# A change to a kernel

A Trainium2 kernel in raw Bass for eight cores. Each change is traced through the code before it is run; then its result is given, and at the end why.

## The inputs

From the reference program:

~~~python
D_MODEL = 1024
BATCH = 4
SEQ = 8192
DEPTH = 1
D_FF = 2816
D_CONV = D_MODEL // 2
D_POOL = D_MODEL - D_CONV
CONV_WIDTH = 31
POOL_WINDOWS = (2, 4, 8, 16)
N_POOL_GROUPS = len(POOL_WINDOWS)
POOL_GROUP = D_POOL // N_POOL_GROUPS
D_IN = 2 * D_CONV + D_POOL
RMS_EPS = 1e-6
LN_EPS = 1e-5
FFN_RES_WEIGHT = 0.5
def setup_inputs(seed: int = 0) -> dict:
    key = jax.random.key(seed)
    ks = jax.random.split(key, 24)
    f32 = jnp.float32
    def nrm(k, shape, fan_in):
        return jax.random.normal(k, shape, f32) * (fan_in ** -0.5)
    def gain(k, n):
        return 1.0 + 0.02 * jax.random.normal(k, (n,), f32)
    def bias(k, n):
        return 0.02 * jax.random.normal(k, (n,), f32)
    return {
        "x": jax.random.normal(ks[0], (BATCH, SEQ, D_MODEL), f32),
        "ffn1_norm": gain(ks[1], D_MODEL),
        "ffn1_w_gate": nrm(ks[2], (D_MODEL, D_FF), D_MODEL),
        "ffn1_w_up": nrm(ks[3], (D_MODEL, D_FF), D_MODEL),
        "ffn1_w_down": nrm(ks[4], (D_FF, D_MODEL), D_FF),
        "mix_norm": gain(ks[5], D_MODEL),
        "w_in": nrm(ks[6], (D_MODEL, D_IN), D_MODEL),
        "conv_dw": nrm(ks[7], (CONV_WIDTH, D_CONV), CONV_WIDTH),
        "conv_dw_b": bias(ks[8], D_CONV),
        "conv_ln_g": gain(ks[9], D_CONV),
        "conv_ln_b": bias(ks[10], D_CONV),
        "conv_pw": nrm(ks[11], (D_CONV, D_CONV), D_CONV),
        "pool_w": nrm(ks[12], (N_POOL_GROUPS, POOL_GROUP, POOL_GROUP), POOL_GROUP),
        "pool_scale": gain(ks[13], D_POOL),
        "w_out": nrm(ks[14], (D_CONV + D_POOL, D_MODEL), D_CONV + D_POOL),
        "ffn2_norm": gain(ks[15], D_MODEL),
        "ffn2_w_gate": nrm(ks[16], (D_MODEL, D_FF), D_MODEL),
        "ffn2_w_up": nrm(ks[17], (D_MODEL, D_FF), D_MODEL),
        "ffn2_w_down": nrm(ks[18], (D_FF, D_MODEL), D_FF),
        "final_norm": gain(ks[19], D_MODEL),
    }
~~~

## The kernel

This version passes the check below. Parts that the changes do not touch are left out, as marked.

~~~python
import numpy as np
import concourse.bass as bass
import concourse.mybir as mybir
from concourse.bass_utils import run_bass_kernel_spmd
F32 = mybir.dt.float32
BF16 = mybir.dt.bfloat16
AF = mybir.ActivationFunctionType
ALU = mybir.AluOpType
D_MODEL = 1024
D_FF = 2816
D_CONV = 512
CONV_W = 31
KC = 8
FCH = 11
CC = 4
HALO = 32
SUBW = 512
TT = 1024
NSLOT = 6
NBANK = 8
NBF = 4
NTMP = 3
NDG = 3
RMS_EPS = 1e-6
LN_EPS = 1e-5
V_FFN1, V_MIX, V_FFN2, V_FIN = 0, 8, 16, 24
V_NORM = (V_FFN1, V_MIX, V_FFN2, V_FIN)
V_CB, V_LNG, V_LNB, V_PSC = 32, 36, 40, 44
V_DW = 48
NV = V_DW + CC * CONV_W
A, B, H = 0, 1, 2
SUB_N = (SUBW, SUBW, HALO)
SUB_SL = (slice(HALO, HALO + SUBW), slice(HALO + SUBW, HALO + TT), slice(0, HALO))
NX = 3
NFIRST = 4
GROUPS = ((0, 4), (4, 4), (8, 3))
class Once:
    def __init__(self, eng):
        self.eng, self.got = eng, {}
    def wait_ge(self, s, v):
        if self.got.get(s.name, 0) < v:
            self.got[s.name] = v
            self.eng.wait_ge(s, v)
def schedule(nt):
    out = []
    early, late = [], []
    def flush(pending):
        out.extend(pending)
        pending.clear()
    def ffn(j, f, subs):
        for s in subs:
            for fc in range(8):
# ... lines 53 to 137 left out
    return out
def bank_table(steps):
    tab = {}
    turns = [0] * NBANK
    held = set()
    at = 0
    def give(lab, hold=False):
        nonlocal at
        while at in held:
            at = (at + 1) % NBANK
        tab[lab] = (at, turns[at])
        turns[at] += 1
        if hold:
            held.add(at)
        at = (at + 1) % NBANK
    for st in steps:
        kind = st[0]
# ... lines 155 to 170 left out
        elif kind in ("norm", "down", "p", "pw", "pool", "wo"):
            give(st)
    return tab
def weight_order(nt):
    out = []
    for j in range(nt):
# ... lines 177 to 198 left out
def build_program(nt=4):
    TOK = nt * TT
    nc = bass.Bass("TRN2", target_bir_lowering=False)
    def din(name, shape):
        return nc.dram_tensor(name, list(shape), F32, kind="ExternalInput").ap()
# ... lines 204 to 206 left out
    ident_d = din("ident", [128, 128])
    W = {}
# ... lines 209 to 213 left out
    W["conv_pw"] = din("conv_pw", [D_CONV, D_CONV])
    W["pool_w"] = din("pool_w", [4 * 128, 128])
    W["w_out"] = din("w_out", [D_MODEL, D_MODEL])
    outT_d = nc.dram_tensor("outT", [D_MODEL, TOK], F32, kind="ExternalOutput").ap()
    WCOLS = HALO + TT
    sb = nc.alloc_sbuf_tensor
    xbuf = [sb(f"x{i}_sb", [128, KC, SUBW], F32) for i in range(NX)]
    xhalo = sb("xh_sb", [128, KC, HALO], F32)
    hT = sb("hT_sb", [128, KC, WCOLS], BF16)
    actT = sb("actT_sb", [128, FCH, WCOLS], BF16)
    wring = [sb(f"wr{i}", [128, 8, 512], BF16) for i in range(NSLOT)]
    bfr = [sb(f"bfr{i}", [128, SUBW], BF16) for i in range(NBF)]
    tmpf = [sb(f"tmpf{i}", [128, SUBW], F32) for i in range(NTMP)]
    stt = [sb(f"stt{i}", [128, SUBW], F32) for i in range(2)]
    lnM = sb("lnM", [128, SUBW], F32)
    lnV = sb("lnV", [128, SUBW], F32)
    ubuf = [sb(f"ubuf{i}", [128, CC, HALO + SUBW], BF16) for i in range(2)]
    pbuf = [sb(f"pbuf{i}", [128, CC, 16 + SUBW], F32) for i in range(2)]
    psc = [sb(f"psc{i}", [128, 16 + SUBW], F32) for i in range(2)]
    flat = actT[:].rearrange("p k c -> p (k c)")
    convo = flat[:, 0:2 * CC * SUBW].bitcast(F32).rearrange("p (k c) -> p k c", k=CC)
    yb = flat[:, 2 * CC * SUBW:3 * CC * SUBW].rearrange("p (k c) -> p k c", k=CC)
    catT = flat[:, 3 * CC * SUBW:5 * CC * SUBW].rearrange("p (k c) -> p k c", k=2 * CC)
    mixed = [sb(f"mixed{i}", [128, SUBW], BF16) for i in range(2)]
    dgr = [sb(f"dgr{i}", [128, 8, 128], BF16) for i in range(NDG)]
    dgp = [sb(f"dgp{i}", [128, 8, 128], BF16) for i in range(NDG)]
    vecs = sb("vecs_sb", [128, NV], F32)
    wh = sb("wh_sb", [128, CC * CONV_W], F32)
    ones = sb("ones_sb", [128, 128], BF16)
    ident = sb("ident_sb", [128, 128], BF16)
    identf = sb("identf_sb", [128, 128], F32)
    epsc = sb("epsc_sb", [128, 2], F32)
    posb = sb("pos_sb", [128, 16], F32)
    rcnt = sb("rcnt_sb", [128, CC, 16], F32)
    fix = sb("fix_sb", [128, 16], F32)
    bank = [nc.alloc_psum_tensor(f"bank{i}", [128, SUBW], F32) for i in range(NBANK)]
    sem = nc.alloc_semaphore
    bank_full = [sem(f"bank_full{i}") for i in range(NBANK)]
    bank_free = [sem(f"bank_free{i}") for i in range(NBANK)]
    w_full = [sem(f"w_full{i}") for i in range(NSLOT)]
    w_first = [[sem(f"w_first{i}_{q}") for q in range(NFIRST)] for i in range(2)]
    x_in = [[sem(f"x_in{i}_{c}") for c in range(KC)] for i in range(NX)]
    xh_in = sem("xh_in")
    x_out = [[sem(f"x_out{i}_{c}") for c in range(KC)] for i in range(NX)]
    c_vecs, c_pos, c_ident = sem("c_vecs"), sem("c_pos"), sem("c_ident")
    const_ready = sem("const_ready")
    sq_done = sem("sq_done")
    sq_used = sem("sq_used")
    rstd_done = sem("rstd_done")
    h_done = sem("h_done")
    fin_done = sem("fin_done")
    dg_done = [sem("dgr_done"), sem("dgp_done")]
    dg_used = [sem("dgr_used"), sem("dgp_used")]
    hist_done = sem("hist_done")
    convo_done = sem("convo_done")
    lnmv_done = sem("lnmv_done")
    lnv_done = sem("lnv_done")
    lnr_done = sem("lnr_done")
    ln_t = sem("ln_t")
    y_done = sem("y_done")
    tree = sem("tree")
    mixed_done = sem("mixed_done")
    steps = schedule(nt)
    BANK = bank_table(steps)
    worder = weight_order(nt)
    WN = {w[0]: n for n, w in enumerate(worder)}
    norms = [st for st in steps if st[0] == "norm"]
    NORM = {st: i for i, st in enumerate(norms)}
    SQ = {}
    for st in steps:
        if st[0] in ("norm", "evac"):
            for c in range(8):
                SQ[st + (c,)] = len(SQ)
    sq_labels = list(SQ)
    SQ_USED = {}
    n_used = 0
    for lab in sq_labels:
        st, c = lab[:-1], lab[-1]
        if st[0] == "norm":
            closes = BANK[st] if c == 7 else None
        else:
            closes = BANK[(("s1", "s2")[c % 2],) + st[1:]] if c >= 6 else None
        if closes is None:
            n_used += 1
            SQ_USED[SQ[lab]] = (sq_used, n_used)
        else:
            SQ_USED[SQ[lab]] = (bank_full[closes[0]], closes[1] + 1)
    TMP = {}
    for st in steps:
        if st[0] in ("up", "ag"):
            TMP[st] = len(TMP)
        elif st[0] == "ln":
            for c in range(CC):
                TMP[st + (c,)] = len(TMP)
    tmp_labels = list(TMP)
    HN = {st: i for i, st in enumerate(st for st in norms if st[2] < 3)}
    FIN = {(st[1], st[3]): i for i, st in enumerate(st for st in norms if st[2] == 3)}
    LN = {(st[1], st[2]): i for i, st in enumerate(st for st in steps if st[0] == "ln")}
    HIST = {(st[1], st[2]): i for i, st in enumerate(st for st in steps if st[0] == "hist")}
    def full_of(lab):
        b, u = BANK[lab]
        return bank_full[b], u + 1
    def free_of(lab):
        b, u = BANK[lab]
        return bank_free[b], u + 1
    def tmp_free(k):
        lab = tmp_labels[k - NTMP]
        if lab[0] == "up":
            return free_of(("upm",) + lab[1:])
        if lab[0] == "ag":
            return free_of(("a",) + lab[1:])
        return y_done, LN[(lab[1], lab[2])] * CC + lab[3] + 1
    def h_label(j, n, s):
        return ("norm", j, n, s)
    def x_of(j, s):
        return xhalo if s == H else xbuf[(2 * j + s) % NX]
    def x_done(j, n, s, c):
        if n == 0:
            if s == H:
                return xh_in, 16
            return x_in[(2 * j + s) % NX][c], 16 * ((2 * j + s) // NX + 1)
        if n == 1:
            return free_of(("down", j, 0, s, 1, c))
        if n == 2:
            return free_of(("wo", j, s, c))
        return free_of(("down", j, 1, s, 1, c))
    def pe_program(t):
        need = Once(t)
        def open_bank(lab):
            b, u = BANK[lab]
            if u:
                need.wait_ge(bank_free[b], u)
            return bank[b], bank_full[b]
        def weights(key, fi=NFIRST - 1):
            n = WN[key]
            if n < 2:
                need.wait_ge(w_first[n][fi], 16)
            else:
                need.wait_ge(w_full[n % NSLOT], 16 * (n // NSLOT + (1 if n % NSLOT > 1 else 0)))
            return wring[n % NSLOT]
        need.wait_ge(const_ready, 4)
        dg_n = [0, 0]
        for st in steps:
            kind, j = st[0], st[1]
            if kind == "norm":
                n = SUB_N[st[3]]
                ps, full = open_bank(st)
                for c in range(KC):
                    q = SQ[st + (c,)]
                    need.wait_ge(sq_done, q + 1)
                    ins = t.matmul(ps[:, 0:n], lhsT=ones[:], rhs=bfr[q % NBF][:, 0:n], start=(c == 0), stop=(c == 7))
                    if c < 7:
                        ins.then_inc(sq_used, 1)
                    else:
                        ins.then_inc(full, 1)
            elif kind == "up":
                _, _, f, s, fc = st
                n, sl = SUB_N[s], SUB_SL[s]
                half, r = divmod(fc, FCH)
                g, fi = divmod(r, 4)
                for nm, key in (("gate", "g"), ("upm", "u")):
                    w = weights((key, j, f, half, g), fi)
                    ps, full = open_bank((nm,) + st[1:])
                    need.wait_ge(h_done, KC * (HN[h_label(j, 2 * f, s)] + 1))
                    for k in range(KC):
                        ins = t.matmul(ps[:, 0:n], lhsT=w[:, k, fi * 128:(fi + 1) * 128], rhs=hT[:, k, sl],
                                       start=(k == 0), stop=(k == KC - 1))
                    ins.then_inc(full, 1)
            elif kind == "down":
                _, _, f, s, half, dc = st
                n, sl = SUB_N[s], SUB_SL[s]
                dg, dl = divmod(dc, 4)
                w0 = weights(("d", j, f, half, dg, 0))
                w1 = weights(("d", j, f, half, dg, 1))
                ps, full = open_bank(st)
                need.wait_ge(*free_of(("upm", j, f, s, half * FCH + FCH - 1)))
                for fl in range(FCH):
                    w = w0 if fl < 8 else w1
                    ins = t.matmul(ps[:, 0:n], lhsT=w[:, fl % 8, dl * 128:(dl + 1) * 128], rhs=actT[:, fl, sl],
                                   start=(fl == 0), stop=(fl == FCH - 1))
                ins.then_inc(full, 1)
            elif kind == "ag":
                _, _, s, c = st
                n, sl = SUB_N[s], SUB_SL[s]
                for nm, key in (("a", "wa"), ("g", "wg")):
# ... lines 399 to 401 left out
                    for k in range(KC):
                        ins = t.matmul(ps[:, 0:n], lhsT=w[:, k, c * 128:(c + 1) * 128], rhs=hT[:, k, sl],
                                       start=(k == 0), stop=(k == KC - 1))
                    ins.then_inc(full, 1)
            elif kind == "p":
                _, _, s, c = st
# ... lines 408 to 410 left out
                for k in range(KC):
                    ins = t.matmul(ps[:, 0:n], lhsT=w[:, k, c * 128:(c + 1) * 128], rhs=hT[:, k, sl],
                                   start=(k == 0), stop=(k == KC - 1))
                ins.then_inc(full, 1)
            elif kind == "conv":
                _, _, s, c = st
# ... lines 417 to 426 left out
                for j0 in range(0, CONV_W, 8):
# ... lines 428 to 435 left out
                    if i < CONV_W - 1:
                        ins.then_inc(dg_used[own], 1)
                    else:
                        ins.then_inc(full, 1)
            elif kind == "evac":
                p1, full1 = open_bank(("s1",) + st[1:])
                p2, full2 = open_bank(("s2",) + st[1:])
                for c in range(2 * CC):
                    q = SQ[st + (c,)]
                    ps, full = (p1, full1) if c % 2 == 0 else (p2, full2)
                    need.wait_ge(sq_done, q + 1)
                    ins = t.matmul(ps[:], lhsT=ones[:], rhs=bfr[q % NBF][:], start=(c < 2), stop=(c >= 6))
                    if c < 6:
                        ins.then_inc(sq_used, 1)
                    else:
                        ins.then_inc(full, 1)
            elif kind == "pw":
                _, _, s, co = st
                w = weights(("pw", j))
                ps, full = open_bank(st)
                need.wait_ge(y_done, CC * (LN[(j, s)] + 1))
                for k in range(CC):
                    ins = t.matmul(ps[:], lhsT=w[:, k, co * 128:(co + 1) * 128], rhs=yb[:, k, :],
                                   start=(k == 0), stop=(k == CC - 1))
                ins.then_inc(full, 1)
            elif kind == "pool":
                _, _, s, g = st
                m = (2 * j + s) * CC + g
                w = weights(("pl", j))
                ps, full = open_bank(st)
                need.wait_ge(mixed_done, m + 1)
                t.matmul(ps[:], lhsT=w[:, g, 0:128], rhs=mixed[m % 2][:], start=True, stop=True).then_inc(full, 1)
            elif kind == "wo":
                _, _, s, dc = st
                w = weights(("wo", j, dc // 4))
                dl = dc % 4
                ps, full = open_bank(st)
                for co in range(CC):
                    need.wait_ge(*free_of(("pw", j, s, co)))
                for g in range(CC):
                    need.wait_ge(*free_of(("pool", j, s, g)))
                for k in range(2 * CC):
                    ins = t.matmul(ps[:], lhsT=w[:, k, dl * 128:(dl + 1) * 128], rhs=catT[:, k, :],
                                   start=(k == 0), stop=(k == 2 * CC - 1))
                ins.then_inc(full, 1)
    def act_program(a):
        need = Once(a)
        need.wait_ge(const_ready, 4)
        need.wait_ge(c_vecs, 16)
        for st in steps:
            kind, j = st[0], st[1]
            if kind == "norm":
                _, _, nn, s = st
                n, sl, i = SUB_N[s], SUB_SL[s], NORM[st]
                for c in range(KC):
                    q = SQ[st + (c,)]
                    need.wait_ge(*x_done(j, nn, s, c))
                    if q >= NBF:
                        need.wait_ge(*SQ_USED[q - NBF])
                    a.activation(out=bfr[q % NBF][:, 0:n], in_=x_of(j, s)[:, c, :], func=AF.Square).then_inc(sq_done, 1)
                need.wait_ge(*full_of(st))
                if i >= 2:
                    old = norms[i - 2]
                    if old[2] < 3:
                        need.wait_ge(h_done, KC * (HN[old] + 1))
                    else:
                        need.wait_ge(fin_done, KC * (FIN[(old[1], old[3])] + 1))
                b = BANK[st][0]
                r = stt[i % 2]
                a.activation(out=r[:, 0:n], in_=bank[b][:, 0:n], func=AF.Ln, scale=1.0 / D_MODEL,
                             bias=epsc[:, 0:1]).then_inc(bank_free[b], 1)
                need.wait_ge(*free_of(st))
                a.activation(out=r[:, 0:n], in_=r[:, 0:n], func=AF.Exp, scale=-0.5).then_inc(rstd_done, 1)
            elif kind == "up":
                n, k = SUB_N[st[3]], TMP[st]
                lab = ("gate",) + st[1:]
                b = BANK[lab][0]
                need.wait_ge(*full_of(lab))
                if k >= NTMP:
                    need.wait_ge(*tmp_free(k))
                a.activation(out=tmpf[k % NTMP][:, 0:n], in_=bank[b][:, 0:n], func=AF.Silu).then_inc(bank_free[b], 1)
            elif kind == "ag":
                n, k = SUB_N[st[2]], TMP[st]
                lab = ("g",) + st[1:]
                b = BANK[lab][0]
                need.wait_ge(*full_of(lab))
                need.wait_ge(*tmp_free(k))
                a.activation(out=tmpf[k % NTMP][:, 0:n], in_=bank[b][:, 0:n], func=AF.Tanh,
                             scale=0.5).then_inc(bank_free[b], 1)
            elif kind == "p":
                _, _, s, c = st
                b = BANK[st][0]
                need.wait_ge(*full_of(st))
                if s == H:
                    a.activation(out=pbuf[0][:, c, 0:16], in_=bank[b][:, 16:32],
                                 func=AF.Identity).then_inc(bank_free[b], 1)
                else:
                    if j > 0:
                        need.wait_ge(mixed_done, (2 * (j - 1) + s + 1) * CC)
                        need.wait_ge(hist_done, 2 * (HIST[(j - 1, s)] + 1))
                    a.activation(out=pbuf[s][:, c, 16:16 + SUBW], in_=bank[b][:],
                                 func=AF.Identity).then_inc(bank_free[b], 1)
            elif kind == "evac":
                s = st[2]
                e = LN[(j, s)]
                for c in range(CC):
                    lab = ("conv", j, s, c)
                    b = BANK[lab][0]
                    need.wait_ge(*full_of(lab))
                    if e > 0:
                        need.wait_ge(ln_t, 2 * CC * e)
                    a.activation(out=convo[:, c, :], in_=bank[b][:], func=AF.Identity,
                                 bias=vecs[:, V_CB + c:V_CB + c + 1]).then_inc(bank_free[b], 1)
                    need.wait_ge(*free_of(lab))
                    q = SQ[st + (2 * c,)]
                    need.wait_ge(*SQ_USED[q - NBF])
                    a.activation(out=bfr[q % NBF][:], in_=convo[:, c, :], func=AF.Copy).then_inc(sq_done, 1)
                    need.wait_ge(*SQ_USED[q + 1 - NBF])
                    a.activation(out=bfr[(q + 1) % NBF][:], in_=convo[:, c, :], func=AF.Square).then_inc(sq_done, 1)
            elif kind == "ln":
                s = st[2]
                e = LN[(j, s)]
                need.wait_ge(*free_of(("s2", j, s)))
                a.activation(out=lnV[:], in_=lnV[:], func=AF.Ln, bias=epsc[:, 1:2]).then_inc(lnv_done, 1)
                need.wait_ge(lnv_done, 2 * e + 1)
                a.activation(out=lnV[:], in_=lnV[:], func=AF.Exp, scale=-0.5).then_inc(lnv_done, 1)
                for c in range(CC):
                    k = TMP[st + (c,)]
                    need.wait_ge(ln_t, 2 * (CC * e + c + 1))
                    if e > 0:
                        need.wait_ge(*full_of(("pw", st[1] if s == B else j - 1, A if s == B else B, CC - 1)))
                    a.activation(out=yb[:, c, :], in_=tmpf[k % NTMP][:], func=AF.Silu,
                                 scale=vecs[:, V_LNG + c:V_LNG + c + 1],
                                 bias=vecs[:, V_LNB + c:V_LNB + c + 1]).then_inc(y_done, 1)
            elif kind == "pw":
                _, _, s, co = st
                b = BANK[st][0]
                need.wait_ge(*full_of(st))
                if (j, s) != (0, A):
                    need.wait_ge(*full_of(("wo", j if s == B else j - 1, A if s == B else B, KC - 1)))
                a.activation(out=catT[:, co, :], in_=bank[b][:], func=AF.Copy).then_inc(bank_free[b], 1)
            elif kind == "pool":
                _, _, s, g = st
                b = BANK[st][0]
                need.wait_ge(*full_of(st))
                a.activation(out=catT[:, CC + g, :], in_=bank[b][:], func=AF.Identity,
                             scale=vecs[:, V_PSC + g:V_PSC + g + 1]).then_inc(bank_free[b], 1)
    def dve_program(v):
        need = Once(v)
        n_tree = [0]
        dg_n = [0]
        psc_n = [0]
        v.memset(ones[:], 1.0).then_inc(const_ready, 1)
        v.memset(epsc[:, 0:1], RMS_EPS).then_inc(const_ready, 1)
        v.memset(epsc[:, 1:2], LN_EPS).then_inc(const_ready, 1)
        for i in range(2):
            v.memset(psc[i][:], 0.0).then_inc(tree, 1)
            n_tree[0] += 1
        need.wait_ge(c_ident, 16)
        v.tensor_copy(out=ident[:], in_=identf[:]).then_inc(const_ready, 1)
        need.wait_ge(c_vecs, 16)
        v.tensor_scalar(out=wh[:], in0=vecs[:, V_DW:V_DW + CC * CONV_W], scalar1=0.5, scalar2=None,
                        op0=ALU.mult).then_inc(const_ready, 1)
        need.wait_ge(c_pos, 16)
        for g in range(CC):
            v.tensor_scalar(out=rcnt[:, g, :], in0=posb[:], scalar1=1.0, scalar2=float(2 ** (g + 1)), op0=ALU.add,
                            op1=ALU.min).then_inc(const_ready, 1)
        need.wait_ge(const_ready, 9)
        v.reciprocal(out=rcnt[:], in_=rcnt[:]).then_inc(const_ready, 1)
        need.wait_ge(const_ready, 10)
        def diag(c):
            for j0 in range(0, CONV_W, 8):
                nj = min(8, CONV_W - j0)
                k = dg_n[0]
                dg_n[0] += 1
                if k >= NDG:
                    need.wait_ge(*DG_USED[0][k - NDG])
                wsl = wh[:, c * CONV_W + j0:c * CONV_W + j0 + nj]
                v.tensor_tensor(out=dgr[k % NDG][:, 0:nj, :], in0=ident[:].unsqueeze(1).to_broadcast([128, nj, 128]),
                                in1=wsl.unsqueeze(2).to_broadcast([128, nj, 128]),
                                op=ALU.mult).then_inc(dg_done[0], 1)
        for st in steps:
            kind, j = st[0], st[1]
            if kind == "norm" and st[2] < 3:
                _, _, nn, s = st
                n, sl, i = SUB_N[s], SUB_SL[s], NORM[st]
                need.wait_ge(rstd_done, i + 1)
                if nn == 0 and j > 0:
                    need.wait_ge(*full_of(("upm", j - 1, 1, s, 2 * FCH - 1)))
                elif nn == 1:
                    need.wait_ge(*full_of(("upm", j, 0, s, 2 * FCH - 1)))
                elif nn == 2:
                    need.wait_ge(*full_of(("p", j, s, CC - 1)))
                for c in range(KC):
                    need.wait_ge(*x_done(j, nn, s, c))
                    col = V_NORM[nn] + c
                    v.scalar_tensor_tensor(out=hT[:, c, sl], in0=x_of(j, s)[:, c, :], scalar=vecs[:, col:col + 1],
                                           in1=stt[i % 2][:, 0:n], op0=ALU.mult, op1=ALU.mult).then_inc(h_done, 1)
            elif kind == "up":
                _, _, f, s, fc = st
                n, sl, k = SUB_N[s], SUB_SL[s], TMP[st]
                half, fl = divmod(fc, FCH)
                lab = ("upm",) + st[1:]
                b = BANK[lab][0]
                need.wait_ge(*full_of(lab))
                need.wait_ge(*free_of(("gate",) + st[1:]))
                if half == 1:
                    need.wait_ge(*full_of(("down", j, f, s, 0, KC - 1)))
                elif f == 1:
                    need.wait_ge(*full_of(("down", j, 0, s, 1, KC - 1)))
                elif j > 0:
                    need.wait_ge(*full_of(("down", j - 1, 1, s, 1, KC - 1)))
                v.tensor_tensor(out=actT[:, fl, sl], in0=bank[b][:, 0:n], in1=tmpf[k % NTMP][:, 0:n],
                                op=ALU.mult).then_inc(bank_free[b], 1)
            elif kind == "down":
                _, _, f, s, half, dc = st
                n = SUB_N[s]
                b = BANK[st][0]
                need.wait_ge(*full_of(st))
                if half == 1:
                    need.wait_ge(*free_of(("down", j, f, s, 0, dc)))
# ... lines 657 to 659 left out
                v.scalar_tensor_tensor(out=xs, in0=bank[b][:, 0:n], scalar=0.5, in1=xs,
                                       op0=ALU.mult, op1=ALU.add).then_inc(bank_free[b], 1)
            elif kind == "ag":
                _, _, s, c = st
                n, k = SUB_N[s], TMP[st]
                b = BANK[("a",) + st[1:]][0]
                need.wait_ge(*full_of(("a",) + st[1:]))
                need.wait_ge(*free_of(("g",) + st[1:]))
                ui = 1 if s == B else 0
                c0 = 0 if s == H else HALO
                if j > 0:
                    need.wait_ge(*full_of(("conv", j - 1, s, c)))
                    need.wait_ge(hist_done, 2 * (HIST[(j - 1, s)] + 1))
                v.scalar_tensor_tensor(out=ubuf[ui][:, c, c0:c0 + n], in0=tmpf[k % NTMP][:, 0:n], scalar=1.0,
                                       in1=bank[b][:, 0:n], op0=ALU.add, op1=ALU.mult).then_inc(bank_free[b], 1)
            elif kind == "conv" and st[3] < 2:
                diag(st[3])
            elif kind == "ln":
                s = st[2]
                e = LN[(j, s)]
                b1, b2 = BANK[("s1", j, s)][0], BANK[("s2", j, s)][0]
                need.wait_ge(*full_of(("s1", j, s)))
                if e > 0:
                    need.wait_ge(ln_t, 2 * CC * e)
                v.tensor_scalar(out=lnM[:], in0=bank[b1][:], scalar1=1.0 / D_CONV, scalar2=None,
                                op0=ALU.mult).then_inc(bank_free[b1], 1)
                need.wait_ge(*free_of(("s1", j, s)))
                v.tensor_tensor(out=lnV[:], in0=lnM[:], in1=lnM[:], op=ALU.mult).then_inc(lnmv_done, 1)
                need.wait_ge(lnmv_done, e + 1)
                need.wait_ge(*full_of(("s2", j, s)))
                v.scalar_tensor_tensor(out=lnV[:], in0=bank[b2][:], scalar=1.0 / D_CONV, in1=lnV[:], op0=ALU.mult,
                                       op1=ALU.subtract).then_inc(bank_free[b2], 1)
# ... lines 692 to 694 left out
                for c in range(CC):
# ... lines 696 to 702 left out
                    v.tensor_tensor(out=tmpf[k % NTMP][:], in0=tmpf[k % NTMP][:], in1=lnM[:],
                                    op=ALU.add).then_inc(ln_t, 1)
            elif kind == "pool":
                _, _, s, g = st
                m = (2 * j + s) * CC + g
                L = 16 + SUBW
# ... lines 709 to 711 left out
                elif j > 0:
                    need.wait_ge(hist_done, 2 * (HIST[(j - 1, B)] + 1))
                else:
                    need.wait_ge(*free_of(("p", 0, H, g)))
                src, sh = pbuf[s][:, g, :], 1
                for _lvl in range(g + 1):
                    to = psc[psc_n[0] % 2]
                    psc_n[0] += 1
                    need.wait_ge(tree, n_tree[0])
                    v.tensor_tensor(out=to[:, sh:L], in0=src[:, sh:L], in1=src[:, 0:L - sh],
                                    op=ALU.add).then_inc(tree, 1)
                    n_tree[0] += 1
                    src, sh = to, sh * 2
                need.wait_ge(tree, n_tree[0])
                if m >= 2:
                    m0 = m - 2
                    need.wait_ge(*full_of(("pool", m0 // (2 * CC), (m0 // CC) % 2, m0 % CC)))
                first = j == 0 and s == A
                ins = v.scalar_tensor_tensor(out=mixed[m % 2][:], in0=src[:, 16:16 + SUBW], scalar=1.0 / 2 ** (g + 1),
                                             in1=pbuf[s][:, g, 16:16 + SUBW], op0=ALU.mult, op1=ALU.subtract)
                ins.then_inc(tree if first else mixed_done, 1)
                if first:
                    n_tree[0] += 1
                    need.wait_ge(tree, n_tree[0])
                    v.tensor_tensor(out=fix[:], in0=src[:, 16:32], in1=rcnt[:, g, :], op=ALU.mult).then_inc(tree, 1)
                    n_tree[0] += 1
                    need.wait_ge(tree, n_tree[0])
                    v.tensor_tensor(out=mixed[m % 2][:, 0:16], in0=fix[:], in1=pbuf[s][:, g, 16:32],
                                    op=ALU.subtract).then_inc(mixed_done, 1)
            elif kind == "wo":
                _, _, s, dc = st
                xs = x_of(j, s)[:, dc, :]
                b = BANK[st][0]
                need.wait_ge(*full_of(st))
                need.wait_ge(*free_of(("down", j, 0, s, 1, dc)))
                v.tensor_tensor(out=xs, in0=bank[b][:], in1=xs,
                                op=ALU.add).then_inc(bank_free[b], 1)
            elif kind == "out":
                s = st[2]
                xs = x_of(j, s)
                nst = ("norm", j, 3, s)
                need.wait_ge(rstd_done, NORM[nst] + 1)
                for c in range(KC):
                    need.wait_ge(*x_done(j, 3, s, c))
                    v.scalar_tensor_tensor(out=xs[:, c, :], in0=xs[:, c, :], scalar=vecs[:, V_FIN + c:V_FIN + c + 1],
                                           in1=stt[NORM[nst] % 2][:], op0=ALU.mult, op1=ALU.mult).then_inc(fin_done, 1)
    DG_USED = ([], [])
    dg_count = [0, 0]
    for st in steps:
        if st[0] == "conv":
            own = 1 if st[3] >= 2 else 0
            for q in range(4):
# ... lines 764 to 766 left out
                else:
                    DG_USED[own].append(full_of(st))
    def pool_program(p):
        need = Once(p)
        w_n = [0]
        dg_n = [0]
        def load_weights(upto):
            while w_n[0] < min(upto, len(worder)):
                n = w_n[0]
                w_n[0] += 1
                if n >= NSLOT:
                    need.wait_ge(*full_of(worder[n - NSLOT][6]))
                _, name, r0, nk, c0, ncols, _ = worder[n]
                src = W[name][r0:r0 + nk * 128, c0:c0 + ncols].rearrange("(k p) c -> p k c", p=128)
                p.dma_start(out=wring[n % NSLOT][:, 0:nk, 0:ncols], in_=src).then_inc(w_full[n % NSLOT], 16)
        def first_weights(piece):
            cols = slice(piece * 128, (piece + 1) * 128)
            for n, name in enumerate(("ffn1_g", "ffn1_u")):
                src = W[name][:, cols].rearrange("(k p) c -> p k c", p=128)
                p.dma_start(out=wring[n][:, :, cols], in_=src).then_inc(w_first[n][piece], 16)
        first_weights(0)
        for c in range(KC):
# ... lines 789 to 794 left out
        load_weights(NSLOT)
        need.wait_ge(const_ready, 10)
        for st in steps:
            kind, j = st[0], st[1]
            if kind == "hist":
# ... lines 800 to 805 left out
                if s == B or j > 0:
                    jj = j if s == B else j - 1
                    for c in range(CC):
                        need.wait_ge(*full_of(("conv", jj, nu, c)))
                p.tensor_copy(out=ubuf[nu][:, :, 0:HALO], in_=ubuf[s][:, :, SUBW:SUBW + HALO]).then_inc(hist_done, 1)
                for c in range(CC):
                    need.wait_ge(*free_of(("p", j, s, c)))
                if s == B or j > 0:
                    need.wait_ge(mixed_done, (2 * jj + nu + 1) * CC)
                p.tensor_copy(out=pbuf[nu][:, :, 0:16], in_=pbuf[s][:, :, SUBW:SUBW + 16]).then_inc(hist_done, 1)
            elif kind == "conv" and st[3] >= 2:
                _, _, s, c = st
                if s == A and c == 2:
                    load_weights(WN[("wo", j, 1)] + 3)
                for j0 in range(0, CONV_W, 8):
# ... lines 821 to 825 left out
                    wsl = wh[:, c * CONV_W + j0:c * CONV_W + j0 + nj]
                    p.tensor_tensor(out=dgp[k % NDG][:, 0:nj, :],
                                    in0=ident[:].unsqueeze(1).to_broadcast([128, nj, 128]),
                                    in1=wsl.unsqueeze(2).to_broadcast([128, nj, 128]),
                                    op=ALU.mult).then_inc(dg_done[1], 1)
            elif kind == "up":
                _, _, f, s, fc = st
                if s == B and fc == 2 * FCH - 1:
                    load_weights(WN[("wp", j)] + 1 if f == 0 else WN[("d", j, 1, 1, 1, 1)] + 3)
        load_weights(len(worder))
    def sp_program(e):
        need = Once(e)
        e.dma_start(out=identf[:], in_=ident_d).then_inc(c_ident, 16)
        e.dma_start(out=vecs[:], in_=vecs_d).then_inc(c_vecs, 16)
        e.dma_start(out=posb[:], in_=pos_d).then_inc(c_pos, 16)
        for st in steps:
            kind, j = st[0], st[1]
            if kind == "load":
                s = st[2]
                i, turn = (2 * j + s) % NX, (2 * j + s) // NX
                if s == H:
                    for piece in range(NFIRST):
                        need.wait_ge(w_first[1][piece], 16)
                    e.dma_start(out=xhalo[:], in_=xT_d[:, 0:HALO].rearrange("(k p) c -> p k c", p=128)).then_inc(xh_in, 16)
                    continue
                if j == 0 and s == B:
                    for piece in range(NFIRST):
                        need.wait_ge(w_first[1][piece], 16)
                if j == 1 and s == A:
                    need.wait_ge(*full_of(("down", 0, 0, B, 0, 0)))
                d0 = HALO + j * TT + s * SUBW
                for c in range(KC):
                    if turn > 0:
                        need.wait_ge(x_out[i][c], 16 * turn)
                    e.dma_start(out=xbuf[i][:, c, :],
                                in_=xT_d[c * 128:(c + 1) * 128, d0:d0 + SUBW]).then_inc(x_in[i][c], 16)
            elif kind == "out":
                s = st[2]
                i = (2 * j + s) % NX
                t0 = j * TT + s * SUBW
                for c in range(KC):
                    need.wait_ge(fin_done, KC * FIN[(j, s)] + c + 1)
                    e.dma_start(out=outT_d[c * 128:(c + 1) * 128, t0:t0 + SUBW],
                                in_=xbuf[i][:, c, :]).then_inc(x_out[i][c], 16)
        for i in range(NX):
            for c in range(KC):
                need.wait_ge(x_out[i][c], 16 * ((2 * nt - 1 - i) // NX + 1))
# ... lines 873 to 879 left out
_CACHE = {}
def _pack_vecs(ffn1_norm, mix_norm, ffn2_norm, final_norm, conv_dw_b, conv_ln_g, conv_ln_b, pool_scale, conv_dw):
    v = np.zeros((128, NV), np.float32)
    def put(col, a):
        a = np.asarray(a, np.float32)
        k = a.shape[0] // 128
        v[:, col:col + k] = a.reshape(k, 128).T
# ... lines 887 to 897 left out
def kernel(x, ffn1_norm, ffn1_w_gate, ffn1_w_up, ffn1_w_down, mix_norm, w_in,
# ... lines 899 to 904 left out
    TOK = T // per_b
# ... lines 906 to 941 left out
~~~

## The check

Each version is built for the chip and then run in the instruction-level simulator with its race detector on. The run must end, and the outputs must be finite and agree with the reference within bounds. A version can fail by a data race, a semaphore race, a deadlock, NaN or inf, wrong values, a read of memory that it has not written, or a refusal by the build. The simulator fills memory that was never written with NaN and refuses most reads of bytes that still belong to an earlier tile. The race detector takes semaphore waits and drains, with what follows from them, as order. Queue order serves between TensorE's matmuls and transposes, except in the row-tile case below; on another engine it does not order a compute instruction's write after an earlier compute instruction's read, whatever the distance. It also counts as data races, when nothing orders them, two engines on one PSUM bank and 32-partition quadrant, reads included; two matmuls from different row tiles of one tiling mode into one bank and quadrant; and two Pool instructions in which different Q7 cores both read or both write the same 16 partitions, the cores being counted from each operand's start partition. A wait on an engine's compute instruction covers its earlier compute instructions. Most reads of SBUF or PSUM bytes last written under another tensor's name are refused, padding included.

## Change 1, to the kernel above

~~~diff
--- before.py
+++ after.py
@@ -19,6 +19,7 @@
 NSLOT = 6
 NBANK = 8
 NBF = 4
+NSQ = 3
 NTMP = 3
 NDG = 3
 RMS_EPS = 1e-6
@@ -223,6 +224,9 @@
     actT = sb("actT_sb", [128, FCH, WCOLS], BF16)
     wring = [sb(f"wr{i}", [128, 8, 512], BF16) for i in range(NSLOT)]
     bfr = [sb(f"bfr{i}", [128, SUBW], BF16) for i in range(NBF)]
+    sqf = [sb(f"sqf{i}", [128, SUBW], F32) for i in range(NSQ)]
+    sqsum = sb("sqsum", [128, SUBW], F32)
+    sqb = [sb(f"sqb{i}", [128, SUBW], BF16) for i in range(2)]
     tmpf = [sb(f"tmpf{i}", [128, SUBW], F32) for i in range(NTMP)]
     stt = [sb(f"stt{i}", [128, SUBW], F32) for i in range(2)]
     lnM = sb("lnM", [128, SUBW], F32)
@@ -233,15 +237,15 @@
     flat = actT[:].rearrange("p k c -> p (k c)")
     convo = flat[:, 0:2 * CC * SUBW].bitcast(F32).rearrange("p (k c) -> p k c", k=CC)
     yb = flat[:, 2 * CC * SUBW:3 * CC * SUBW].rearrange("p (k c) -> p k c", k=CC)
+    mixed = [flat[:, (10 + i) * SUBW:(11 + i) * SUBW] for i in range(2)]
     catT = flat[:, 3 * CC * SUBW:5 * CC * SUBW].rearrange("p (k c) -> p k c", k=2 * CC)
-    mixed = [sb(f"mixed{i}", [128, SUBW], BF16) for i in range(2)]
     dgr = [sb(f"dgr{i}", [128, 8, 128], BF16) for i in range(NDG)]
     dgp = [sb(f"dgp{i}", [128, 8, 128], BF16) for i in range(NDG)]
     vecs = sb("vecs_sb", [128, NV], F32)
     wh = sb("wh_sb", [128, CC * CONV_W], F32)
     ones = sb("ones_sb", [128, 128], BF16)
     ident = sb("ident_sb", [128, 128], BF16)
-    identf = sb("identf_sb", [128, 128], F32)
+    identf = lnM[:, 0:128]
     epsc = sb("epsc_sb", [128, 2], F32)
     posb = sb("pos_sb", [128, 16], F32)
     rcnt = sb("rcnt_sb", [128, CC, 16], F32)
@@ -259,6 +263,8 @@
     const_ready = sem("const_ready")
     sq_done = sem("sq_done")
     sq_used = sem("sq_used")
+    nsq_done = sem("nsq_done")
+    nsq_added = sem("nsq_added")
     rstd_done = sem("rstd_done")
     h_done = sem("h_done")
     fin_done = sem("fin_done")
@@ -281,7 +287,7 @@
     NORM = {st: i for i, st in enumerate(norms)}
     SQ = {}
     for st in steps:
-        if st[0] in ("norm", "evac"):
+        if st[0] == "evac":
             for c in range(8):
                 SQ[st + (c,)] = len(SQ)
     sq_labels = list(SQ)
@@ -289,10 +295,7 @@
     n_used = 0
     for lab in sq_labels:
         st, c = lab[:-1], lab[-1]
-        if st[0] == "norm":
-            closes = BANK[st] if c == 7 else None
-        else:
-            closes = BANK[(("s1", "s2")[c % 2],) + st[1:]] if c >= 6 else None
+        closes = BANK[(("s1", "s2")[c % 2],) + st[1:]] if c >= 6 else None
         if closes is None:
             n_used += 1
             SQ_USED[SQ[lab]] = (sq_used, n_used)
@@ -310,6 +313,8 @@
     FIN = {(st[1], st[3]): i for i, st in enumerate(st for st in norms if st[2] == 3)}
     LN = {(st[1], st[2]): i for i, st in enumerate(st for st in steps if st[0] == "ln")}
     HIST = {(st[1], st[2]): i for i, st in enumerate(st for st in steps if st[0] == "hist")}
+    def sq_sums(i, c):
+        return 7 * i + max(c, 1)
     def full_of(lab):
         b, u = BANK[lab]
         return bank_full[b], u + 1
@@ -358,14 +363,9 @@
             if kind == "norm":
                 n = SUB_N[st[3]]
                 ps, full = open_bank(st)
-                for c in range(KC):
-                    q = SQ[st + (c,)]
-                    need.wait_ge(sq_done, q + 1)
-                    ins = t.matmul(ps[:, 0:n], lhsT=ones[:], rhs=bfr[q % NBF][:, 0:n], start=(c == 0), stop=(c == 7))
-                    if c < 7:
-                        ins.then_inc(sq_used, 1)
-                    else:
-                        ins.then_inc(full, 1)
+                i = NORM[st]
+                need.wait_ge(nsq_added, sq_sums(i, KC - 1))
+                t.matmul(ps[:, 0:n], lhsT=ones[:], rhs=sqb[i % 2][:, 0:n], start=True, stop=True).then_inc(full, 1)
             elif kind == "up":
                 _, _, f, s, fc = st
                 n, sl = SUB_N[s], SUB_SL[s]
@@ -464,7 +464,7 @@
                 w = weights(("pl", j))
                 ps, full = open_bank(st)
                 need.wait_ge(mixed_done, m + 1)
-                t.matmul(ps[:], lhsT=w[:, g, 0:128], rhs=mixed[m % 2][:], start=True, stop=True).then_inc(full, 1)
+                t.matmul(ps[:], lhsT=w[:, g, 0:128], rhs=mixed[m % 2], start=True, stop=True).then_inc(full, 1)
             elif kind == "wo":
                 _, _, s, dc = st
                 w = weights(("wo", j, dc // 4))
@@ -488,11 +488,11 @@
                 _, _, nn, s = st
                 n, sl, i = SUB_N[s], SUB_SL[s], NORM[st]
                 for c in range(KC):
-                    q = SQ[st + (c,)]
+                    q = KC * i + c
                     need.wait_ge(*x_done(j, nn, s, c))
-                    if q >= NBF:
-                        need.wait_ge(*SQ_USED[q - NBF])
-                    a.activation(out=bfr[q % NBF][:, 0:n], in_=x_of(j, s)[:, c, :], func=AF.Square).then_inc(sq_done, 1)
+                    if q >= NSQ:
+                        need.wait_ge(nsq_added, sq_sums(*divmod(q - NSQ, KC)))
+                    a.activation(out=sqf[q % NSQ][:, 0:n], in_=x_of(j, s)[:, c, :], func=AF.Square).then_inc(nsq_done, 1)
                 need.wait_ge(*full_of(st))
                 if i >= 2:
                     old = norms[i - 2]
@@ -548,9 +548,11 @@
                                  bias=vecs[:, V_CB + c:V_CB + c + 1]).then_inc(bank_free[b], 1)
                     need.wait_ge(*free_of(lab))
                     q = SQ[st + (2 * c,)]
-                    need.wait_ge(*SQ_USED[q - NBF])
+                    if q >= NBF:
+                        need.wait_ge(*SQ_USED[q - NBF])
                     a.activation(out=bfr[q % NBF][:], in_=convo[:, c, :], func=AF.Copy).then_inc(sq_done, 1)
-                    need.wait_ge(*SQ_USED[q + 1 - NBF])
+                    if q + 1 >= NBF:
+                        need.wait_ge(*SQ_USED[q + 1 - NBF])
                     a.activation(out=bfr[(q + 1) % NBF][:], in_=convo[:, c, :], func=AF.Square).then_inc(sq_done, 1)
             elif kind == "ln":
                 s = st[2]
@@ -592,7 +594,7 @@
             v.memset(psc[i][:], 0.0).then_inc(tree, 1)
             n_tree[0] += 1
         need.wait_ge(c_ident, 16)
-        v.tensor_copy(out=ident[:], in_=identf[:]).then_inc(const_ready, 1)
+        v.tensor_copy(out=ident[:], in_=identf).then_inc(const_ready, 1)
         need.wait_ge(c_vecs, 16)
         v.tensor_scalar(out=wh[:], in0=vecs[:, V_DW:V_DW + CC * CONV_W], scalar1=0.5, scalar2=None,
                         op0=ALU.mult).then_inc(const_ready, 1)
@@ -616,9 +618,20 @@
                                 op=ALU.mult).then_inc(dg_done[0], 1)
         for st in steps:
             kind, j = st[0], st[1]
-            if kind == "norm" and st[2] < 3:
+            if kind == "norm":
                 _, _, nn, s = st
                 n, sl, i = SUB_N[s], SUB_SL[s], NORM[st]
+                for c in range(1, KC):
+                    need.wait_ge(nsq_done, KC * i + c + 1)
+                    if sq_sums(i, c) > 1:
+                        need.wait_ge(nsq_added, sq_sums(i, c) - 1)
+                    if c == KC - 1 and i >= 2:
+                        need.wait_ge(*full_of(norms[i - 2]))
+                    v.tensor_tensor(out=(sqb[i % 2] if c == KC - 1 else sqsum)[:, 0:n],
+                                    in0=(sqf[KC * i % NSQ] if c == 1 else sqsum)[:, 0:n],
+                                    in1=sqf[(KC * i + c) % NSQ][:, 0:n], op=ALU.add).then_inc(nsq_added, 1)
+                if nn == 3:
+                    continue
                 need.wait_ge(rstd_done, i + 1)
                 if nn == 0 and j > 0:
                     need.wait_ge(*full_of(("upm", j - 1, 1, s, 2 * FCH - 1)))
@@ -727,7 +740,7 @@
                     m0 = m - 2
                     need.wait_ge(*full_of(("pool", m0 // (2 * CC), (m0 // CC) % 2, m0 % CC)))
                 first = j == 0 and s == A
-                ins = v.scalar_tensor_tensor(out=mixed[m % 2][:], in0=src[:, 16:16 + SUBW], scalar=1.0 / 2 ** (g + 1),
+                ins = v.scalar_tensor_tensor(out=mixed[m % 2], in0=src[:, 16:16 + SUBW], scalar=1.0 / 2 ** (g + 1),
                                              in1=pbuf[s][:, g, 16:16 + SUBW], op0=ALU.mult, op1=ALU.subtract)
                 ins.then_inc(tree if first else mixed_done, 1)
                 if first:
@@ -835,7 +848,7 @@
         load_weights(len(worder))
     def sp_program(e):
         need = Once(e)
-        e.dma_start(out=identf[:], in_=ident_d).then_inc(c_ident, 16)
+        e.dma_start(out=identf, in_=ident_d).then_inc(c_ident, 16)
         e.dma_start(out=vecs[:], in_=vecs_d).then_inc(c_vecs, 16)
         e.dma_start(out=posb[:], in_=pos_d).then_inc(c_pos, 16)
         for st in steps:
~~~

### Trace

1. Hunks in order.
- `NSQ = 3` is new.
- New SBUF: `sqf` 3x2048 B, `sqsum` 2048 B, `sqb` 2x1024 B per partition.
- `mixed` stops being its own tensor and becomes two slices of `flat`, that is, of `actT`.
- `identf` becomes `lnM[:, 0:128]`.
- New semaphores `nsq_done` and `nsq_added`.
- `SQ` now numbers only evac labels, and `closes` is reduced to match.
- `sq_sums(i, c)` is new.
- The PE norm is one matmul on `sqb[i % 2]`; eight are removed along with their `sq_done` waits.
- The PE pool matmul drops `[:]` on `mixed`.
- ACT norm squares go to `sqf` under `nsq_added`; the `SQ_USED` wait goes.
- ACT evac gains `if q >= NBF`.
- DVE copies the new `identf`, and the norm step, now including nn == 3, gains seven adds.
- The pool write to `mixed` and the SP load of `identf` lose `[:]`.

2. Does it fit? Bytes per partition:
- xbuf 49152, xhalo 1024, hT 16896, actT 23232, wring 49152: 139456.
- bfr 4096, sqf 6144, sqsum 2048, sqb 2048, tmpf 6144, stt 4096, lnM and lnV 4096: 168128.
- ubuf 8704, pbuf 16896, psc 4224, dgr 6144, dgp 6144: 210240.
- vecs 688, wh 496, ones 256, ident 256, epsc 8, posb 64, rcnt 256, fix 64: 212328.

The Trainium skill's SBUF page gives about 208 KiB usable, about 212,800. The margin is about 500 B; rounding the few odd sizes to 32 B takes about 56. It fits on the printed tensors, and it would not have fitted with a separate 2048-byte `mixed`.

3. Where does `mixed` land? In units of SUBW = 512 bf16 elements of `flat`:
- `convo` is 0 to 2*4*512 = 4096, units 0-7.
- `yb` is 4096 to 6144, units 8-11, one unit per k.
- `catT` is 6144 to 10240, units 12-19.
- `mixed[0]` is (10)*512 = 5120 to 5632, unit 10; `mixed[1]` is unit 11.

So `mixed[0]` is byte for byte `yb[:, 2, :]`, and `mixed[1]` is `yb[:, 3, :]`. `flat` holds 11*1056 = 11616 elements, so units 20 and 21 (to 11264) are unused by the other views. The overlap is with a live operand, not with dead space.

4. Is this overlap ordered? The accesses to units 10 and 11 are:
- ACT ln writes `yb[:, c, :]` for c = 2, 3, after `ln_t` and, for e > 0, the previous subtile's last pw. It increments `y_done`.
- PE pw reads all of `yb` after `y_done`, CC*(LN+1), for each of four co.
- DVE pool writes `mixed[m % 2]` for each of the four g.
- PE pool reads it after `mixed_done`.

For j = 0, s = A: g = 0 and 2 write unit 10, g = 1 and 3 write unit 11. The printed DVE pool waits are `hist_done` or `free_of(("p", 0, H, g))`, its own `tree`, and, for m >= 2, `full_of` the pool matmul m-2. None names `y_done` or a pw bank of the same subtile. Lines 709-711 are left out; the visible alternatives concern history in `pbuf`.

5. Could an earlier DVE wait supply that order? In ln, DVE reuses `tmpf` through `tmp_free`: with NTMP = 3, the c = 3 entry reuses the slot of c = 0, so DVE can learn `y_done` for c = 0 only. That covers neither c = 2, 3 nor any pw read. DVE does nothing in a pw step. If steps run ln, pw, pool, DVE goes from its last `ln_t` into the pool tree and writes unit 10 for g = 0. Meanwhile ACT may not have run its Silu of c = 2, and PE's four pw groups still have to read it. Write-write with ACT and write-after-read with PE are both open. The pool wait on m-2 at g = 2 would cover earlier pw matmuls, but g = 0 and g = 1 have already written, with m-2 belonging to the preceding subtile.

6. What if pool precedes ln in the steps? ACT then waits for each pool bank before it writes `yb`, which orders that pair; the next subtile's pool write would need the pw reads covered, for instance by DVE's `full_of(wo)`. `schedule` is left out, so the order is not printed. What is printed points to pw first: ACT's write of `catT` in pw carries the explicit wait for the previous `wo`, while ACT's pool write to `catT` carries none, as if pw had already established it. This is an indication, not proof, because a pool bank's full count could also cover an earlier wo on PE.

7. Does `mixed` inside `actT` disturb the FFN? Units 10-11 lie in rows fl = 4 (columns 896 up) and fl = 5. DVE itself waits for each `down` bank of FFN1 before the mixer, so FFN1 reads come before. For FFN2, DVE waits for an upm bank that PE fills after its pool work. No further fault is established there.

8. Norm counts. Add c of norm i is increment number 7i + c, equal to `sq_sums(i, c)`.
- i = 0: c = 1 needs `nsq_done` 2 and no earlier add; c = 2 needs added 1; c = 7 writes `sqb[0]` after added 6; PE waits 7.
- ACT q = 3 waits `sq_sums(0, 0)` = 1, the add that consumed chunks 0 and 1; q = 8 (i = 1, c = 0) waits `sq_sums(0, 5)` = 5.
- i = 1, c = 1 waits added 7 before rewriting `sqsum`, which covers the read at c = 7 of norm 0.
- i = 2, c = 7 waits `full_of(norms[0])`, closing the reuse of `sqb[0]`.

Chunk 0 is slot 8i % 3, matching `KC * i % NSQ`. Halo width 32 is written and read alike. Operands are SBUF fp32 or bf16 on VectorE, and bf16 on PE: legal.

9. Is there a cycle from the nn == 3 adds? They stand in the norm step, ahead of `out`; ACT's squares need `x_done` from DVE's earlier down steps; PE needs added 7(i+1). All waits point to the same or an earlier step. `continue` skips only `hT`.

10. The removed squares leave `bfr` to evac. Each evac increments `sq_used` six times on PE and `n_used` counts six. With NBF = 4 the new guards skip only q = 0 to 3, the unused slots. Counts agree.

11. Is `identf` in `lnM` safe? SP writes it under `c_ident`; DVE reads it after 16. The copy increments `const_ready`, and DVE waits 9 and 10 before any ln write. The bytes keep one tensor name. Closed.

12. Weighing. The norm rewrite, space and `identf` hold. The fault is `mixed` on `yb[:, 2:4, :]`: DVE's first two pool writes of a subtile have no printed wait on ACT's Silu or PE's pw reads. The hidden schedule could place pool first and save it, but the indications favour pw first. Wrong values could follow, but the race detector is expected to report the unordered accesses first.

Verdict before the run: it fails with a data race (chance of passing: 13 in 100).

### Result

The version failed with a data race.

~~~text
RaceCondition: Single-core race (core 0)
WRITE(actT_sb) without proper synchronization with prior op WRITE(actT_sb) which is Activation instruction #167, but this WRITE is only synchronized with Activation instructions through #165.
Prior Instruction I-13917 : ACT Activation out=[dt.bfloat16@actT_sb_set+5120:[[11616, 128], [1, 512]]] in=[dt.float32@tmpf2_set:[[512, 128], [1, 512]], dt.float32@vecs_sb_set+42:[[172, 128], [1, 1]], dt.float32@vecs_sb_set+38:[[172, 128], [1, 1]], 0] func=ActivationFunctionType.Silu  update:S[y_done]++1
Current Instruction I-16762 : DVE TensorScalarPtr out=[dt.bfloat16@actT_sb_set+5120:[[11616, 128], [1, 512]]] in=[dt.float32@psc0_set+16:[[528, 128], [1, 512]], 0.5, dt.float32@pbuf0_set+16:[[2112, 128], [1, 512]]] op0=AluOpType.mult reverse0=False op1=AluOpType.subtract reverse1=False apply_transpose=False is_tensor_scalar_addr=False is_scalar_tensor_tensor=True is_tensor_tensor_scan=False negate_second_output=False  update:S[tree]++1
~~~

## Trying a fix

Steps 3 and 5 found it: offset 5120 is unit 10, `yb[:, 2, :]` and `mixed[0]`. ACT #167 is the Silu for c = 2; the DVE write (scale 0.5, `tree`) is the first subtile's g = 0, ordered only through #165. Units 20 and 21 free both slices.

~~~diff
--- before.py
+++ after.py
@@ -238,5 +238,5 @@
     convo = flat[:, 0:2 * CC * SUBW].bitcast(F32).rearrange("p (k c) -> p k c", k=CC)
     yb = flat[:, 2 * CC * SUBW:3 * CC * SUBW].rearrange("p (k c) -> p k c", k=CC)
-    mixed = [flat[:, (10 + i) * SUBW:(11 + i) * SUBW] for i in range(2)]
+    mixed = [flat[:, (20 + i) * SUBW:(21 + i) * SUBW] for i in range(2)]
     catT = flat[:, 3 * CC * SUBW:5 * CC * SUBW].rearrange("p (k c) -> p k c", k=2 * CC)
     dgr = [sb(f"dgr{i}", [128, 8, 128], BF16) for i in range(NDG)]
~~~

The slices now end at element 11264 of 11616, beyond `catT`, and add no SBUF. New neighbours are FFN rows 9 and 10: DVE's earlier `down` waits cover FFN1 reads, and its later `upm` waits cover pool matmuls on PE. The `m - 2` wait still guards slot reuse. The left-out schedule could still hide a fault in the norm rewrite, but its counts agree, so passing is likely. Chance of passing: 88 in 100.

The patched version passed the check.

The run confirms that units 20 and 21 free both slices, and the check found no second fault; the patched version was not run on a chip. The patch cures the fault and gives up nothing: `mixed` stays in `actT`. That earlier `down` waits cover FFN1's reads leans on the left-out `schedule`, which the pass bears out. If `schedule` puts pw before pool, waits in the pool branch for the subtile's last `pw` bank should mend it too, with more order than needed; that was not run.

## Why change 1 failed

The rule is the detector's: two engines' accesses to the same bytes, one of them a write, need a semaphore wait or a drain, or what follows from one, between them. The Trainium skill's architecture overview agrees that the engines run in parallel unless a semaphore stands between them. Before the change `mixed` was a tensor of its own, so no order with `yb` was needed.

A chip would be exposed too: if DVE wrote first, Silu would overwrite `mixed`; if it wrote before pw's matmuls read, they would take pool data as `yb`.

The trace in hindsight. The forecast before the run was right. Step 3 found the overlap by arithmetic and step 4 found the missing wait; the message confirms both. Step 5's bound, that `tmpf` reuse can show DVE the Silu of c = 0 only, fits the count at which the message says DVE's order ends.

Steps 4 to 6 rested on left-out lines (`schedule` and the start of the pool branch); the result settles that nothing there orders DVE's write after the Silu of c = 2. That PE's pw reads of `yb` race too is likely, but the message does not name them. The patched version keeps the space total and the norm rewrite of steps 2 and 8 to 11, and its pass fits their closing.

To carry over. When a buffer of its own becomes a slice of a shared one, compute its element range against every other view, and for each overlap in which one side writes find what orders the two engines that touch it.
